# Two-layer trunk: convolution, paged stick-breaking attention, pooling mixer, gated FFN

A Trainium2 kernel in Tile, and a series of changes to it. Each change is traced through the code, then its result is given.

The kernel runs 1024 prompt tokens and 64 sample tokens through two layers, in the token groups `GA` and `GB`, taken together as `GT` in the second layer's mixer. Most large products split fp32 operands into a rounded part and a remainder in float32r and add three matmuls in PSUM. Attention and convolution are generators whose `yield` points let their pieces be written between the projection blocks; `attention` pipelines `s1` to `s4` over 32 units, and `sample` walks 48 steps over paged keys and values. PE multiplies and transposes into PSUM, ACT and DVE evacuate and combine, and SP moves data. Under `tc.manual_schedule()` the written order matters, while Tile supplies the semaphores and gives out slots by tag.

## The inputs

The reference program's inputs, by name, type and shape:

~~~text
x_prompt: float32 [1, 1024, 1024]
x_sample: float32 [8, 8, 1024]
cache_k: float32 [1, 80, 128, 8, 64]
cache_v: float32 [1, 80, 128, 8, 64]
state_conformer: float32 [1, 8, 30, 512]
state_shortconv: float32 [1, 8, 2, 512]
state_pool: float32 [1, 8, 15, 512]
page_table: int32 [8, 8]
norm_mix_g: float32 [2, 1024]
norm_ffn_g: float32 [2, 1024]
norm_final_g: float32 [1024]
w_in_even: float32 [1, 1024, 2560]
conv_a_w: float32 [1, 31, 512]
conv_a_b: float32 [1, 512]
ln_a_g: float32 [1, 512]
ln_a_b: float32 [1, 512]
sb_bias: float32 [1, 8]
w_out_even: float32 [1, 1024, 1024]
w_in_odd: float32 [1, 1024, 2048]
conv_c_w: float32 [1, 3, 512]
pool_w: float32 [1, 4, 128, 128]
pool_scale: float32 [1, 512]
w_out_odd: float32 [1, 1024, 1024]
w_ffn_in: float32 [2, 1024, 5632]
w_ffn_out: float32 [2, 2816, 1024]
~~~

## The kernel

This version passes the check below. Parts that the changes do not touch are left out, as marked.

~~~python
from contextlib import ExitStack
import concourse.bass as bass
import concourse.tile as tile
from concourse import mybir
from concourse._compat import with_exitstack
from concourse.masks import make_identity
F = mybir.dt.float32
FR = mybir.dt.float32r
I32 = mybir.dt.int32
AF = mybir.ActivationFunctionType
OP = mybir.AluOpType
PSUM = bass.MemoryType.PSUM
DRAM = bass.MemoryType.DRAM
D = 1024
SEQ = 1024
NS = 64
T = SEQ + NS
KC = D // 128
FFN = 2816
NF = FFN // 128
CW = 31
EPS = 1e-6
EXT = CW - 1 + SEQ
SCW = 8 + CW - 1
def f32(ap):
    return ap.bitcast(F)
# ... lines 27 to 32 left out
HALF = 512
GA = Grp(0, HALF, (0, 1, 512, 0))
GB = Grp(HALF, T, (0, 2, 288, 0))
GT = Grp(0, T, (0, 1, 512, 0), (1, 2, 288, 512))
# ... lines 37 to 40 left out
def trunk_kernel(ctx, tc, x_prompt, x_sample, cache_k, cache_v, state_conformer, state_shortconv, state_pool,
# ... lines 42 to 46 left out
    consts = ctx.enter_context(tc.tile_pool(name="consts", bufs=1))
    wpool = ctx.enter_context(tc.tile_pool(name="wpool", bufs=3))
    hpool = ctx.enter_context(tc.tile_pool(name="hpool", bufs=1))
    dram = ctx.enter_context(tc.tile_pool(name="dram", bufs=1, space=DRAM))
    ctx.enter_context(tc.manual_schedule())
    x1stack = ExitStack()
    x1p = x1stack.enter_context(tc.tile_pool(name="x1b", bufs=1, side="right"))
    x1 = [x1p.tile([128, 2, GB.n], FR, name=f"x1_{c}") for c in range(KC)]
    gstack = ExitStack()
    tmpbox = [gstack.enter_context(tc.tile_pool(name="tmpg", bufs=4, side="right")), 640]
    def tmp():
        return tmpbox[0].tile([128, tmpbox[1]], F, name="tmp")
    ident = consts.tile([128, 128], F, name="ident")
    make_identity(nc, ident)
    ones = consts.tile([128, 128], F, name="ones")
    dve.memset(ones, 1.0)
    eps = consts.tile([128, 1], F, name="eps")
    dve.memset(eps, EPS)
    par = consts.tile([128, 208], F, name="par")
    CONVW, MIXG, FFNG, FING, CONVB, LNG, LNB, SCWT, PSC = 0, 124, 140, 156, 164, 168, 172, 176, 188
    ss = consts.tile([128, 1152], F, name="ss")
    pool.memset(ss, 0.0)
    rr = consts.tile([128, T], F, name="rr")
    rstd = consts.tile([128, 9], F, name="rstd")
    nw = consts.tile([128, 2, 9], F, name="nw")
    hb = hpool.tile([128, KC, T], F, name="hb")
    park = dram.tile([128, KC, T], F, name="park")
# ... lines 74 to 83 left out
    def add_out(w, g, o):
        seq.append((add_load(w.rearrange("(k p) n -> p k n", p=128)[:, 2 * g:2 * g + 2, o * 512:o * 512 + 512], 2),
                    None, 0))
    def add_ffn(l, plain, both=True):
        for g in range(NF // 2):
            for f in (2 * g, 2 * g + 1):
# ... lines 90 to 103 left out
    EVEN = [(j, c) for c in range(4) for j in (0, 1, 2, 3)] + [(4, c) for c in range(4)]
# ... lines 105 to 111 left out
    ODD = [(j, c) for c in range(4) for j in (3, 1, 2, 0)]
# ... lines 113 to 121 left out
    def w_load(upto):
        while nxt[0] < min(upto, len(loads)) and nxt[0] - 4 not in stage:
            i = nxt[0]
            src, kt = loads[i]
            stage[i] = wpool.tile([128, 1024], F, name="stage", bufs=4)
# ... lines 127 to 132 left out
    def w_split(upto):
        while nxt[1] < min(upto, len(seq)):
# ... lines 135 to 137 left out
            hl = wpool.tile([128, 2, 1024], FR, name="hl", bufs=3)
# ... lines 139 to 145 left out
            else:
                sg, su = stage.get(a), stage.get(b)
                if r == 0:
                    sums["a"], sums["b"] = (sums["p"].tile([128, n], F, name=f"sum{n}") for n in (1024, 512))
# ... lines 150 to 164 left out
                else:
                    while parts_:
                        parts_.pop(0)()
                    if r == 2:
                        sums["c"] = sums["p"].tile([128, 512], F, name="sum_c")
# ... lines 170 to 176 left out
    def w_next(live=0):
# ... lines 178 to 181 left out
        return hls.pop(j)
    def mm3(g, acc, wh, wl, x, first, last):
        for s, (w, xi) in enumerate(((wh, 0), (wh, 1), (wl, 0))):
            for b, (c0, c1) in enumerate(g.blocks):
# ... lines 186 to 188 left out
    def split(dst, src, g=None, on=None):
# ... lines 190 to 192 left out
        else:
            act.activation(dst[:, 0], src, AF.Copy, scale=g)
            dve.scalar_tensor_tensor(dst[:, 1], src, g, f32(dst[:, 0]), op0=OP.mult, op1=OP.subtract)
    def add_squares(g, src, first):
        if first:
            act.activation(ss[:, g.cs], src, AF.Square)
# ... lines 199 to 298 left out
    def low(n=0):
        while len(lowq) > n:
            lowq.pop(0)()
    def prep(g, x, n, gain, squares=False):
        o, i = x[n][:, :, :g.n], hb[:, n, g.cs]
        act.activation(o[:, 0], i, AF.Copy, scale=gain)
# ... lines 305 to 313 left out
        def fin(n, a):
            added(g, hb[:, n, g.cs], a)
            add_squares(g, hb[:, n, g.cs], n == 0)
# ... lines 317 to 337 left out
    def norm_hooks(g, ps, count=D, at=(4, 6)):
# ... lines 339 to 341 left out
        return {at[0]: [fa], at[1]: [lambda: norm_b(g, ps, box["d"])]}
    def out_block(g, a, h, i, hh, first=True, last=True):
        for k in range(2):
            mm3(g, a, h[:, 0, k, i * 128:i * 128 + 128], h[:, 1, k, i * 128:i * 128 + 128], hh[:, k],
                first and k == 0, last and k == 1)
    def out_both(g, accs, hh, fin, slot, ready=lambda: None):
        a, h = {}, {}
        for n0 in (0, 4):
# ... lines 350 to 364 left out
    def run_ffn(g, accs, ps, hidp, x, last, sig=False, slot=lambda: None, forms=None, plain=NF,
                free=lambda: None, hw=None, both=True):
        G = NF // 2
# ... lines 368 to 386 left out
        def to_hid(f):
            if f // 2 not in hid:
                hid[f // 2] = hidp.tile([128, 2, 2, hw or n], FR, name="hid")[:, :, :, :n]
# ... lines 390 to 402 left out
            def fin():
                (dve if both and f == NF - 1 else pool).tensor_tensor(t[:, :n], t[:, :n], u[:, :n], op=OP.mult)
                late.append(lambda: split(dst, t[:, :n]))
# ... lines 406 to 413 left out
        def strassen(f):
# ... lines 415 to 432 left out
            G_, U, P = tmp(), tmp(), tmp()
# ... lines 434 to 486 left out
    pt = consts.tile([1, 64], I32, name="pt")
# ... lines 488 to 490 left out
    brow = consts.tile([128, 2], F, name="brow")
    bh = consts.tile([128, 2, 8], F, name="bh")
    late8 = consts.tile([128, 8], F, name="late8")
    early = consts.tile([128, 8], F, name="early")
    halo = consts.tile([128, 4, CW - 1], F, name="halo")
    ip = consts.tile([128, 8], I32, name="ip")
    ij = consts.tile([128, 8], I32, name="ij")
# ... lines 498 to 511 left out
    x1ap = astack.enter_context(tc.tile_pool(name="x1a", bufs=1, side="right"))
    x1a = [x1ap.tile([128, 2, GA.n], FR, name=f"x1a_{c}") for c in range(KC)]
    pstack = ExitStack()
    mp = pstack.enter_context(tc.tile_pool(name="mp", bufs=2, space=PSUM))
    accstack = ExitStack()
    accbox = {}
    def acc_pool(g, bufs):
        accstack.close()
        accbox["p"] = accstack.enter_context(tc.tile_pool(name=f"acc{g.c0}_{g.n}", bufs=bufs, space=PSUM))
        accbox["g"] = g
    def accs():
        return accbox["p"].tile([128, len(accbox["g"].blocks), 512], F, name="acc")
    def ms():
        return mp.tile([128, 512], F, name="m")
    acc_pool(GA, 3)
    kstack = ExitStack()
    kp_ = kstack.enter_context(tc.tile_pool(name="kpool", bufs=1))
    kall = kp_.tile([128, 4, T], F, name="kall")
# ... lines 530 to 532 left out
    st = ststack.enter_context(tc.tile_pool(name="start", bufs=1, side="right"))
    pr1 = st.tile([128, 128], F, name="pr1")
    pr2 = st.tile([128, 128], F, name="pr2")
# ... lines 536 to 538 left out
    def load_x(hf, t):
        c = slice(hf * 512, hf * 512 + 512)
        xt[hf, t] = st.tile([128, D // 2], F, name="xt", bufs=10)
# ... lines 542 to 610 left out
        def f(a, t=None):
            held["v"] = tmp() if t is None else t
            rescaled(g, held["v"], a)
        return f
    def ev_ag(g, c):
        def f(a, s=None):
            t, s = held.pop("v"), tmp() if s is None else s
            rescaled(g, s, a)
            act.activation(s[:, :g.n], s[:, :g.n], AF.Sigmoid)
            o = aall[:, c]
            pool.tensor_tensor(o[:, g.cs], t[:, :g.n], s[:, :g.n], op=OP.mult)
            def g2():
                if g is GA:
                    act.activation(halo[:, c], o[:, HALF - (CW - 1):HALF], AF.Copy)
                else:
                    crow = rowp["crow"]
                    m = ms()
                    n0 = SEQ - (CW - 1)
                    pe.transpose(m[:T - n0, 0:128], o[:, n0:T], ident)
                    act.activation(crow[:T - n0, c * 128:c * 128 + 128], m[:T - n0, 0:128], AF.Copy)
                    if c == 3:
                        sp.dma_start(conv_p[0, 0], crow[0:CW - 1])
                        for b in range(8):
                            sp.dma_start(conv_s[0, b, CW - 1 - 8:], crow[CW - 1 + 8 * b:CW - 1 + 8 * b + 8])
                glu_done.add((g.c0, c))
            post.append(g2)
        return f
    def rows_out(g, src, dst_p, dst_s, hp):
        kt = tmp().rearrange("p (t c) -> p t c", t=5)
        m = ms()
# ... lines 641 to 649 left out
        if g is GB:
            sp.dma_start(dst_s.rearrange("a b q h d -> (a b q) (h d)")[:, c], kt[:64, 4])
    def ev_q(g, hp):
        return lambda a: scaled(g, qall[:, hp, g.cs], a)
    def ev_k(g, hp):
        def f(a):
            scaled(g, kall[:, hp, g.cs], a)
            post.append(lambda: rows_out(g, kall[:, hp, g.cs], k_p, k_s, hp))
        return f
    def ev_v(g, hp):
        def f(a):
            t = tmp()
            scaled(g, t[:, :g.n], a)
            post.append(lambda: rows_out(g, t, v_p, v_s, hp))
        return f
    OFF = 5
    def conv_a(ep, cp):
        g, last = GA, []
        for c in range(4):
# ... lines 669 to 671 left out
            ext = ep.tile([128, CW - 1 + HALF], F, name="ext")
            a2 = ep.tile([128, HALF], F, name="a2", bufs=2)
            acc = cp.tile([128, 512], F, name="cacc", bufs=2)
            pool.memset(ext[:, 0:CW - 1], 0.0)
            act.activation(ext[:, CW - 1:], a, AF.Copy)
            def otap(j):
                t = a2 if j == 0 else ep.tile([128, HALF], F, name="tapb", bufs=2)
# ... lines 679 to 698 left out
    def conv_b(ep, cp):
        stc = {}
        def load_state(c):
            stc[c] = ep.tile([128, 2, 128], F, name="stc", bufs=2)
# ... lines 703 to 706 left out
        for c in range(4):
            assert (GB.c0, c) in glu_done
            a, s = aall[:, c, HALF:SEQ], tok(aall[:, c, SEQ:T])
            ext = ep.tile([128, CW - 1 + HALF + 8 * SCW], F, name="ext")
            es = ext[:, CW - 1 + HALF:].rearrange("p (b r) -> p b r", b=8)
            acc = cp.tile([128, 512], F, name="cacc")
# ... lines 713 to 722 left out
            taps = par[:, CONVW + c:CONVW + 4 * CW:4][:, None, :].to_broadcast([128, 8, CW])
            def steps(q0):
                p = tmp()[:, 0:16 * CW].rearrange("p (q b j) -> p q b j", q=2, b=8)
                for q in range(2):
                    dve.tensor_tensor(p[:, q], es[:, :, q0 + q:q0 + q + CW], taps, op=OP.mult)
                dve.tensor_reduce(new[:, q0:q0 + 2], p, axis=mybir.AxisListType.X, op=OP.add)
            LATE = 6
            todo = list(range(0, 8, 2))
            new = ep.tile([128, 8, 8], F, name="snew")
            for j in range(CW):
# ... lines 733 to 742 left out
                if j // 2 >= LATE and todo:
                    steps(todo.pop(0))
                yield 1
            act.activation(a, acc, AF.Copy)
            act.activation(s, new.rearrange("p q b -> p b q"), AF.Identity, bias=pc(CONVB + c))
            yield 1
    def conv_norm(g):
# ... lines 750 to 756 left out
        for c in range(5):
            if c < 4:
                dve.tensor_tensor(aall[:, c, cs], aall[:, c, cs], rr[:, cs], op=OP.subtract)
            if c:
                add_squares(g, aall[:, c - 1, cs], c == 1)
            if g is GB or c % 2 or c == 4:
                yield 1
            if g is GB:
# ... lines 765 to 772 left out
        for c in range(5):
            if c < 4:
                dve.tensor_tensor(aall[:, c, cs], aall[:, c, cs], rr[:, cs], op=OP.mult)
            if c:
                y = aall[:, c - 1, cs]
                t = tmp()
                act.activation(t[:, :n], y, AF.Sigmoid, scale=pc(LNG + c - 1), bias=pc(LNB + c - 1))
                act.activation(y, y, AF.Identity, scale=pc(LNG + c - 1), bias=pc(LNB + c - 1))
                dve.tensor_tensor(y, y, t[:, :n], op=OP.mult)
            if g is GB or c % 2 or c == 4:
                yield 1
            if g is GB:
                yield 1
    def attention(g):
        i0, i1 = g.t0, g.t0 + 4
        NKEY = 128 * i1
        units = [(h, i) for h in range(8) for i in range(i1 - 1, i0 - 1, -1)]
        with ExitStack() as es_:
            pa = es_.enter_context(tc.tile_pool(name=f"pa{g.c0}", bufs=1))
            zp = es_.enter_context(tc.tile_pool(name=f"zp{g.c0}", bufs=1, space=PSUM, side="right"))
            op_ = es_.enter_context(tc.tile_pool(name=f"op{g.c0}", bufs=1, space=PSUM, side="right"))
            qz = [pa.tile([128, HALF], FR, name=f"qz{i}") for i in range(2)]
            for i in range(2):
                pool.memset(f32(qz[i][64 - 64 * i:128 - 64 * i]), 0.0)
            kt_, qa, vrow, small = {}, {}, {}, []
            def operands(h):
                hp, hh = divmod(h, 2)
                r, o = slice(hh * 64, hh * 64 + 64), slice(64 - hh * 64, 128 - hh * 64)
                k = kt_[h] = pa.tile([128, NKEY], FR, name="kt", bufs=2)
                q = qa[h] = pa.tile([128, HALF], FR, name="qa", bufs=2)
                ks, qs = kall[r, hp, 0:NKEY], qall[r, hp, g.c0:g.c0 + HALF]
                small.append(lambda: act.activation(k[r], ks, AF.Copy))
                small.append(lambda: act.activation(q[r], qs, AF.Copy))
                for c in range(0, NKEY, 512):
                    small.append(lambda c=c: dve.tensor_tensor(k[o, c:c + 512], ks[:, c:c + 512],
                                                               f32(k[r, c:c + 512]), op=OP.subtract))
                small.append(lambda: act.activation(q[o], qs, AF.Copy))
                small.append(lambda: dve.tensor_tensor(qz[hh][r], qs, f32(q[r]), op=OP.subtract))
            def load_v(h):
                vrow[h] = pa.tile([128, i1, 64], F, name="vrow", bufs=2)
                sp.dma_start(vrow[h], v_p[0, 0].rearrange("(t p) h d -> p t h d", p=128)[:, 0:i1, h])
            bt, qt, wt = {}, {}, {}
            def s1(u):
                h, i = units[u]
                n = 128 * (i + 1)
                nb = 1 if n <= 512 else 2
                w = n // nb
                nm = max(w, 256)
                z = zp.tile([128, 1 if g is GA else 2, 512], F, name="z2")
                for b in range(nb):
                    for s, q in enumerate((qa[h], qz[h % 2])):
                        pe.matmul(z[:, b, :nm], q[:, (i - i0) * 128:(i - i0) * 128 + 128], kt_[h][:, b * w:b * w + nm],
                                  start=s == 0, stop=s == 1)
                q = qt[u] = pa.tile([128, NKEY], F, name="q2", bufs=2)
                be = bt[u] = pa.tile([128, NKEY], F, name="be", bufs=2)
                for o, sgn, bi in ((q, -0.125, 1), (be, 0.125, 0)):
                    act.activation(o[:, :n].rearrange("p (b w) -> p b w", b=nb), z[:, 0:nb, :w], AF.Sigmoid,
                                   scale=sgn, bias=bh[:, bi, h:h + 1])
                pool.memset(be[:, n - 1:n], 0.0)
            def s2(u):
                n = 128 * (units[u][1] + 1)
# ... lines 834 to 841 left out
            def s3(u):
                i = units[u][1]
                be = bt.pop(u)
                w = wt[u] = pa.tile([128, i1, 128], F, name="wt")
                for j0 in range(0, i + 1, 4):
                    n = min(4, i + 1 - j0)
                    m = ms().rearrange("p (j n) -> p j n", j=4)
                    for j in range(n):
                        pe.transpose(m[:, j], be[:, (j0 + j) * 128:(j0 + j) * 128 + 128], ident)
                    act.activation(w[:, j0:j0 + n], m[:, :n], AF.Copy)
            def s4(u):
                h, i = units[u]
                hp, hh = divmod(h, 2)
                w = wt.pop(u)
                o = op_.tile([64, 128], F, name="o2")
                for j in range(i + 1):
                    pe.matmul(o, vrow[h][:, j], w[:, j], start=j == 0, stop=j == i)
                act.activation(qall[hh * 64:hh * 64 + 64, hp, i * 128:i * 128 + 128], o, AF.Copy)
            load_v(0)
            operands(0)
            while small:
                small.pop(0)()
            for _ in range(3):
                yield 1
            for u in range(len(units) + 3):
                if u >= 3:
                    s4(u - 3)
                if 2 <= u < len(units) + 2:
                    s3(u - 2)
                if 1 <= u < len(units) + 1:
                    s2(u - 1)
                if g is GB:
                    yield 1
                if u < len(units):
                    h, r = divmod(u, 4)
                    if r == 0 and h < 7:
# ... lines 878 to 881 left out
                for _ in range(2):
                    if small:
                        small.pop(0)()
                yield 1
    def sample():
        units = [(bp, kb, b2) for bp in range(4) for kb in range(3) for b2 in range(2)]
        kpages = [(2 * bp + b2) * 8 + 3 * kb + i for bp, kb, b2 in units for i in range((3, 3, 2)[kb])]
        NK = 1032
        NB = (384, 384, 264)
        with ExitStack() as es_:
            sa = es_.enter_context(tc.tile_pool(name="sa", bufs=1))
            zp = es_.enter_context(tc.tile_pool(name="zps", bufs=1, space=PSUM, side="right"))
            op_ = es_.enter_context(tc.tile_pool(name="ops", bufs=1, space=PSUM, side="right"))
            kst = {}
            KP = 6
            def load_k(upto):
                while len(kst) < min(upto, 64):
                    j = kpages[len(kst)]
                    kst[j] = sa.tile([128, 512], F, name="kst", bufs=KP)
                    page_to(kst[j], cache_k, j)
            qb = sa.tile([128, 2, 576], FR, name="qb")
            pool.memset(f32(qb), 0.0)
            sel = sa.tile([128, 4, 2, 16], F, name="sel")
            pool.memset(sel, 0.0)
            for i in range(2):
                r = slice(64 * i, 64 * i + 64)
                act.activation(sel[r, :, i], ident[r, r].rearrange("p (h x) -> p h x", h=4), AF.Copy)
            vnew = sa.tile([128, 512], F, name="vnew")
            pool.memset(vnew[64:128], 0.0)
            sp.dma_start(vnew[0:64], v_s.rearrange("a b q h d -> (a b q) (h d)"))
            def fill_q(bp):
                t = qb.rearrange("p b (h x) -> p b h x", h=4)
                for hh in range(2):
                    r = slice(hh * 64, hh * 64 + 64)
                    i = qall[r, :, SEQ + 16 * bp:SEQ + 16 * bp + 16].rearrange("p h (b q) -> p b h q", b=2)
                    o = [t[r, :, :, 64 * s + 8 * hh:64 * s + 8 * hh + 8] for s in range(2)]
                    act.activation(o[0], i, AF.Copy)
                    dve.tensor_tensor(o[1], i, f32(o[0]), op=OP.subtract)
            vst, nv = {}, [0]
            def load_v(upto):
                while nv[0] < min(upto, 32):
                    i = nv[0]
                    nv[0] += 1
                    bp, k = divmod(i, 8)
                    vst[i] = sa.tile([128, 2, 512], F, name="vst", bufs=2)
                    for b2 in range(2):
                        page_to(vst[i][:, b2], cache_v, (2 * bp + b2) * 8 + k)
            z, zs, bet, qf, kth = {}, {}, {}, {}, {}
            def trans(u, pr, i):
                bp, kb, b2 = units[u]
                n = (3, 3, 2)[kb]
                j = (2 * bp + b2) * 8 + 3 * kb
                if i == 0:
                    load_k(kpages.index(j) + n)
                    kth[u, pr] = sa.tile([128, 2, 2, 384], FR, name="kth", bufs=2)
                t = kth[u, pr]
                if True:
                    m = ms()
                    for pg in range(n):
                        pe.transpose(m[:, pg * 128:pg * 128 + 128],
                                     kst[j + pg][:, (2 * pr + i) * 128:(2 * pr + i) * 128 + 128], ident)
                    h = t[:, 0, i, :n * 128]
                    act.activation(h, m[:, :n * 128], AF.Copy)
                    dve.tensor_tensor(t[:, 1, i, :n * 128], m[:, :n * 128], f32(h), op=OP.subtract)
                if i and pr:
                    load_k(kpages.index(j) + n + KP)
                if i and kb == 2:
                    b = 2 * bp + b2
                    new = knew[:, 2 * pr:2 * pr + 2, 8 * b:8 * b + 8]
                    act.activation(t[:, 0, :, 256:264], new, AF.Copy)
                    dve.tensor_tensor(t[:, 1, :, 256:264], new, f32(t[:, 0, :, 256:264]), op=OP.subtract)
            def score(u, pr):
                bp, kb, b2 = units[u]
                if pr == 0:
                    z[u] = zp.tile([128, 512], F, name="z")
# ... lines 957 to 963 left out
            def score_b(u):
                bp, kb, b2 = units[u]
                n = NB[kb]
                zu = z.pop(u)
                if b2 == 0:
                    zs[bp] = sa.tile([128, 384], F, name="zs")
                r = slice(64 * b2, 64 * b2 + 64)
                act.activation(zs[bp][r, :n], zu[64:128, :n], AF.Copy)
                dve.tensor_tensor(zs[bp][r, :n], zu[0:64, :n], zs[bp][r, :n], op=OP.add)
                if b2 == 1:
                    if kb == 0:
                        bet[bp] = sa.tile([128, NK], F, name="bet")
                        qf[bp] = sa.tile([128, NK], F, name="qf")
                    o = 384 * kb
                    act.activation(bet[bp][:, o:o + n], zs[bp][:, :n], AF.Sigmoid, scale=0.125, bias=brow[:, 0:1])
                    act.activation(qf[bp][:, o:o + n], zs[bp][:, :n], AF.Sigmoid, scale=-0.125, bias=brow[:, 1:2])
            wx, wts, osum = {}, {}, {}
            def weights(bp):
                b, q = bet[bp], qf[bp]
                new = q[:, 1024:NK][:, ::-1]
                dve.tensor_tensor(b[:, 1024:], b[:, 1024:], early, op=OP.mult)
                dve.tensor_tensor_scan(new, new, late8[:, ::-1], 1.0, op0=OP.mult, op1=OP.max)
                for c, i in ((slice(512, 1024), q[:, 1024:1025]), (slice(0, 512), q[:, 512:513])):
                    past = q[:, c][:, ::-1]
                    dve.tensor_tensor_scan(past, past, ones[:, 0:1].to_broadcast([128, 512]), i, op0=OP.mult,
                                           op1=OP.mult)
                    yield
            def weights_b(bp):
                b, q = bet[bp], qf.pop(bp)
                dve.tensor_tensor(b[:, 0:NK - 1], b[:, 0:NK - 1], q[:, 1:NK], op=OP.mult)
                wx[bp] = sa.tile([128, 128], F, name="wx")
                dve.memset(wx[bp], 0.0)
                for b2 in range(2):
                    c = 8 * (2 * bp + b2)
                    act.activation(wx[bp][64 * b2:64 * b2 + 64, c:c + 8], b[64 * b2:64 * b2 + 64, 1024:], AF.Copy)
            def weights_t(bp):
                def part(c0, n):
                    if c0 == 0:
                        wts[bp] = sa.tile([128, 9, 128], F, name="wts")
                    t, m = wts[bp], ms()
                    for c in range(n):
                        src = bet[bp][:, (c0 + c) * 128:(c0 + c) * 128 + 128] if c0 < 8 else wx.pop(bp)
                        pe.transpose(m[:, c * 128:c * 128 + 128], src, ident)
                    act.activation(t[:, c0:c0 + n], m[:, :n * 128].rearrange("p (c r) -> p c r", r=128), AF.Copy)
                part(0, 4)
                return [lambda: part(4, 4)], lambda: (part(8, 1), bet.pop(bp))
            def turned(bp):
                first, new = weights_t(bp)
                pvs = [lambda i=i: (pv(i), pv(i + 1)) for i in range(8 * bp, 8 * bp + 8, 2)]
                pvs[0] = lambda f=pvs[0]: (f(), new())
                soon.extend(first)
                pvq.extend(pvs)
            fins = []
            def pv(i):
                bp, k = divmod(i, 8)
                if k == 0:
                    osum[bp] = op_.tile([128, 512], F, name="o")
                o = osum[bp]
                load_v(i + 1)
                for b2 in range(2):
                    r = slice(64 * b2, 64 * b2 + 64)
                    pe.matmul(o[r], wts[bp][:, k, r], vst[i][:, b2], start=k == 0, stop=False)
                vst.pop(i)
                load_v(i + 3)
                if k < 7:
                    return
                for b2 in range(2):
                    r = slice(64 * b2, 64 * b2 + 64)
                    pe.matmul(o[r], wts[bp][:, 8, r], vnew, start=False, stop=True)
                ob = tmp()[:, 0:512]
                act.activation(ob, o, AF.Copy)
                def fin():
                    m = ms()
                    for hp in range(4):
                        pe.matmul(m[:, hp * 32:hp * 32 + 32], ob[:, hp * 128:hp * 128 + 128],
                                  sel[:, hp].rearrange("p b x -> p (b x)"), start=True, stop=True)
                    mv = m[:, 0:128].rearrange("p (h b y q) -> p h b y q", h=4, b=2, y=2)
                    c0 = SEQ + 16 * bp
                    for hh in range(2):
                        r = slice(hh * 64, hh * 64 + 64)
                        act.activation(qall[r, :, c0:c0 + 16].rearrange("p h (b q) -> p h b q", b=2),
                                       mv[r, :, :, hh], AF.Copy)
                fins.append(fin)
            load_k(KP)
            steps = [(u, pr) for u in range(len(units)) for pr in range(2)]
            chain = {}
            pvq, soon = [], []
            fill_q(0)
            load_v(2)
            for _ in range(6):
                yield 1
            for i in range(2):
                trans(*steps[0], i)
                yield 1
            s = 0
            while s < len(steps) or chain or pvq or fins:
                todo = fins[:] + chain.pop(s, [])
                fins.clear()
                for f in todo:
                    f()
                if s + 1 < len(steps):
                    trans(*steps[s + 1], 0)
                if s < len(steps):
                    yield 1 if todo else 2
                if s + 1 < len(steps):
                    trans(*steps[s + 1], 1)
                while soon:
                    soon.pop(0)()
                if s < len(steps):
                    yield 2
                if s < len(steps):
                    u, pr = steps[s]
                    bp, kb, b2 = units[u]
                    score(u, pr)
                    if pr:
                        score_b(u)
                    if (kb, b2, pr) == (2, 1, 1):
                        if bp < 3:
                            fill_q(bp + 1)
# ... lines 1083 to 1085 left out
                            chain.setdefault(s + d, []).append(f)
                        chain.setdefault(s + (4 if bp < 3 else 5), []).append(
                            lambda bp=bp: turned(bp))
                if pvq and (s % 2 == 0 or s >= len(steps)):
                    pvq.pop(0)()
                s += 1
                yield 2
    def in_proj(g, x, first, slot):
        evs = [(ev_av, ev_ag, ev_q, ev_k, ev_v)[j](g, c) for j, c in EVEN]
        for i in range(first, len(evs)):
            h = w_next()
            a = accs()
            if i == first and first:
                box = {}
                block(g, a, h, x, mid=lambda: box.setdefault("d", norm_a(g, ms, D)))
                held_back = a
                continue
            elif i == first + 1 and first:
                block(g, a, h, x)
                norm_b(g, ms, box["d"])
                evs[first](held_back)
                evs[i](a)
                for j in range(2):
                    evs[j](None, raw[j])
            else:
                rest = g is GA and i == len(evs) - 1
                block(g, a, h, x, slot=None if rest else slot)
                flush()
                evs[i](a)
                if rest:
                    continue
            slot()
    phase = {}
    def flow_ab():
        while "start" not in phase:
            yield None
        with tc.tile_pool(name="conv", bufs=1) as ep, \
                tc.tile_pool(name="cacc", bufs=1, space=PSUM, side="right") as cp:
            yield from conv_a(ep, cp)
        yield from conv_norm(GA)
        while "B" not in phase:
            yield None
        yield from attention(GA)
# ... lines 1129 to 1147 left out
    rowp["crow"] = rstack.enter_context(tc.tile_pool(name="crowp", bufs=1, side="right")).tile(
# ... lines 1149 to 1154 left out
    hidp = hstack.enter_context(tc.tile_pool(name="hid0", bufs=2, side="right"))
    knew = hstack.enter_context(tc.tile_pool(name="knewp", bufs=1, side="right")).tile([128, 4, NS], F, name="knew")
    def flow_c():
        yield from attention(GB)
        kstack.close()
        with tc.tile_pool(name="convb", bufs=1) as ep, \
                tc.tile_pool(name="caccb", bufs=1, space=PSUM, side="right") as cp:
            conv, attn = conv_b(ep, cp), sample()
            some, wait = True, False
            while some:
                some = False
                piece = next(attn, 0)
                if piece != 1:
                    wait = not wait
                    if wait or not piece:
                        some = next(conv, 0) != 0
                some = some or piece != 0
# ... lines 1172 to 1177 left out
    run_out(GA, accs, x1, FFNG, slot=bg)
    def last_a(hh):
        drain()
        for o in range(2):
# ... lines 1182 to 1200 left out
    def to_mixer(hh):
        assert not sq and not jobs
        def ready():
            nonlocal x1
            gstack.close()
            r1p = r1stack.enter_context(tc.tile_pool(name="r1", bufs=1, side="right"))
            x1 = [(x1[c], r1p.tile([128, 2, GB.n], FR, name=f"x1t_{c}"), HALF) for c in range(KC)]
            tmpbox[:] = [tstack.enter_context(tc.tile_pool(name="tmps", bufs=3, side="right")), 1152]
        def fin(n, a):
            added(GB, hb[:, n, GB.cs], a)
            sp.dma_start(park[:, n, GB.cs], hb[:, n, GB.cs])
            prep(GB, [x[1] for x in x1], n, pc(MIXG + 8 + n))
            add_squares(GB, hb[:, n, GB.cs], n == 0)
            low(2)
# ... lines 1215 to 1217 left out
    def make_forms(g, fp, gcol):
# ... lines 1219 to 1221 left out
        xs = [fp.tile([128, 3 * w2], F, name=f"xs{k}") for k in range(4)]
        tt = [[fp.tile([128, 2, g.n], FR, name=f"tt{k}_{i}") for i in range(2)] for k in range(4)]
# ... lines 1224 to 1258 left out
    with tc.tile_pool(name="hid0b", bufs=2) as hidp:
        fstack = ExitStack()
        fp = sums["p"] = fstack.enter_context(tc.tile_pool(name="forms", bufs=1))
# ... lines 1262 to 1266 left out
                def f(n=n, x=x1[n]):
                    o, i, gain = x[:, :, :HALF], hb[:, n, GA.cs], pc(MIXG + 8 + n)
                    act.activation(o[:, 0], i, AF.Copy, scale=gain)
                    lowq.append(lambda: dve.scalar_tensor_tensor(o[:, 1], i, gain, f32(o[:, 0]), op0=OP.mult,
                                                                 op1=OP.subtract))
                    low(2)
# ... lines 1273 to 1284 left out
    UX = 15 + SEQ
    with tc.tile_pool(name="mx", bufs=1) as mx:
        st2 = mx.tile([128, 2, 512], F, name="st2")
# ... lines 1288 to 1290 left out
        pws = mx.tile([128, 4, 128], F, name="pws")
        sp.dma_start(pws, pool_w[0].rearrange("g c d -> c g d"))
        pwp = mx.tile([128, 2, 4, 128], FR, name="pwp")
# ... lines 1294 to 1296 left out
        rowc = mx.tile([128, 512], F, name="rowc")
        rowu = mx.tile([128, 512], F, name="rowu")
        cur = {}
        def ev_gb(c):
            def f(a):
                t = tmp()
                scaled(GT, t[:, :T], a)
                dve.tensor_tensor(hb[:, c], hb[:, c], t[:, :T], op=OP.mult)
            return f
        def ev_gc(c):
            def f(a):
                cur["gc"] = tmp()
                scaled(GT, cur["gc"][:, :T], a)
            return f
        def ev_xv(c):
            def f(a):
                t = tmp()
                scaled(GT, t[:, :T], a)
                g = cur.pop("gc")
                def f2():
                    pool.tensor_tensor(g[:, :T], g[:, :T], t[:, :T], op=OP.mult)
                    ext = mx.tile([128, 2 + SEQ + 80], F, name="ext1")
                    es = ext[:, 2 + SEQ:].rearrange("p (b r) -> p b r", b=8)
                    pool.memset(ext[:, 0:2], 0.0)
                    act.activation(ext[:, 2:2 + SEQ], g[:, 0:SEQ], AF.Copy)
                    act.activation(es[:, :, 2:], tok(g[:, SEQ:T]), AF.Copy)
                    m = ms()
                    pe.transpose(m[:, 0:16], st2[:16, 0, c * 128:c * 128 + 128], ident[:16, :16])
                    act.activation(es[:, :, 0:2], m[:, 0:16].rearrange("p (b r) -> p b r", b=8), AF.Copy)
                    def rows():
                        m = ms()
                        pe.transpose(m[:66, 0:128], g[:, SEQ - 2:T], ident)
                        act.activation(rowc[:66, c * 128:c * 128 + 128], m[:66, 0:128], AF.Copy)
                        if c == 3:
                            sp.dma_start(sc_p[0, 0], rowc[0:2])
                            for b in range(8):
                                sp.dma_start(sc_s[0, b], rowc[2 + 8 * b + 6:2 + 8 * b + 8])
                    post.append(rows)
                    y = hb[:, c]
                    for j in range(3):
                        w = pc(SCWT + j * 4 + c)
                        for o, i in ((y[:, 0:SEQ], ext[:, j:j + SEQ]), (tok(y[:, SEQ:T]), es[:, :, j:j + 8])):
                            if j == 0:
                                dve.tensor_scalar(o, i, w, None, op0=OP.mult)
                            else:
                                dve.scalar_tensor_tensor(o, i, w, o, op0=OP.mult, op1=OP.add)
                post.append(f2)
            return f
        def ev_u(c):
            def f(a):
                t = tmp()
                scaled(GT, t[:, :T], a)
                def f2():
                    ux = mx.tile([128, UX + 8 * 23], F, name="ux")
                    us = ux[:, UX:].rearrange("p (b r) -> p b r", b=8)
                    pool.memset(ux[:, 0:15], 0.0)
                    act.activation(ux[:, 15:UX], t[:, 0:SEQ], AF.Copy)
                    act.activation(us[:, :, 15:], tok(t[:, SEQ:T]), AF.Copy)
                    m = ms()
                    pe.transpose(m[:, 0:120], st2[:120, 1, c * 128:c * 128 + 128], ident[:120, :120])
                    act.activation(us[:, :, 0:15], m[:, 0:120].rearrange("p (b r) -> p b r", b=8), AF.Copy)
                    m = ms()
                    pe.transpose(m[:79, 0:128], t[:, SEQ - 15:T], ident)
                    act.activation(rowu[:79, c * 128:c * 128 + 128], m[:79, 0:128], AF.Copy)
                    if c == 3:
                        sp.dma_start(pool_p[0, 0], rowu[0:15])
                        for b in range(8):
                            sp.dma_start(pool_s[0, b, 7:15], rowu[15 + 8 * b:15 + 8 * b + 8])
                    e = mx.tile([128, UX + 8 * 23], F, name="e")
                    n = UX + 8 * 23
                    dve.tensor_tensor(e[:, 1:n], ux[:, 1:n], ux[:, 0:n - 1], op=OP.add)
                    bufs = [e, ux]
                    lo = 1
                    for d in range(c):
                        s, o = bufs
                        sh = 2 << d
                        dve.tensor_tensor(o[:, lo + sh:n], s[:, lo + sh:n], s[:, lo:n - sh], op=OP.add)
                        lo += sh
                        bufs = [o, s]
                    s = bufs[0]
                    w = 2 << c
                    ssm = s[:, UX:].rearrange("p (b r) -> p b r", b=8)
                    pl = t
                    dve.scalar_tensor_tensor(pl[:, w:SEQ], s[:, 15 + w:UX], 1.0 / w, t[:, w:SEQ], op0=OP.mult,
                                             op1=OP.subtract)
                    dve.scalar_tensor_tensor(tok(pl[:, SEQ:T]), ssm[:, :, 15:], 1.0 / w, tok(t[:, SEQ:T]),
                                             op0=OP.mult, op1=OP.subtract)
                    dve.tensor_tensor(s[:, 15:15 + w], s[:, 15:15 + w], rcnt[:, 0:w], op=OP.mult)
                    dve.tensor_tensor(pl[:, 0:w], s[:, 15:15 + w], t[:, 0:w], op=OP.subtract)
                    pp = mx.tile([128, 2, T], FR, name="pp")
                    split(pp, pl[:, :T])
                    def mixed(blocks):
                        for c0, c1 in blocks:
                            m = ms()
                            for s_, (wi, xi) in enumerate(((0, 0), (0, 1), (1, 0))):
                                pe.matmul(m[:, :c1 - c0], pwp[:, wi, c], pp[:, xi, c0:c1], start=s_ == 0,
                                          stop=s_ == 2)
                            act.activation(hb[:, 4 + c, c0:c1], m[:, :c1 - c0], AF.Copy, scale=pc(PSC + c))
                    def f3():
                        mixed(GT.blocks[:2])
                        post.append(lambda: mixed(GT.blocks[2:]))
                    post.append(f3)
                post.append(f2)
            return f
        evs = [(ev_gb, ev_gc, ev_xv, ev_u)[j](c) for j, c in ODD]
        KS = [4, 5, 6, 7, 0, 1, 2, 3]
# ... lines 1403 to 1409 left out
    xp = x1h.enter_context(tc.tile_pool(name="x1h", bufs=1))
    W2 = GB.n // 2
    b2 = [xp.tile([128, 2, GB.n], FR, name=f"b2_{k}") for k in range(4)]
    b1 = [xp.tile([128, 2, W2], FR, name=f"b1_{k}") for k in range(4)]
    tstack.close()
    tmpbox[:] = [tstack.enter_context(tc.tile_pool(name="tmpo", bufs=2, side="right")), 576]
    acc_pool(GB, 3)
    fstack = ExitStack()
    sums["p"] = fstack.enter_context(tc.tile_pool(name="sums1", bufs=1))
# ... lines 1419 to 1433 left out
    def forms_a(ep):
        for _ in range(3):
            yield 1
        dg = norm_a(GA, ms, D, ep.tile([128, 1024], F, name="fa"))
# ... lines 1438 to 1442 left out
        for k in range(4):
            fa, fb = (ep.tile([128, 1024], F, name=n) for n in ("fa", "fb"))
# ... lines 1445 to 1477 left out
    with tc.tile_pool(name="fab", bufs=1) as ep:
# ... lines 1479 to 1491 left out
    fp = fstack.enter_context(tc.tile_pool(name="forms1", bufs=1))
    tmpbox[:] = [ystack0.enter_context(tc.tile_pool(name="tmph", bufs=4, side="right")), 640]
    hidp1 = ystack0.enter_context(tc.tile_pool(name="hid1", bufs=2, side="right"))
    xs = [fp.tile([128, 2 * GB.n], F, name=f"xs{k}") for k in range(4)]
    L, R = slice(0, W2), slice(W2, GB.n)
# ... lines 1497 to 1510 left out
    def free_a():
# ... lines 1512 to 1518 left out
        def last_part(k):
            if k == 0:
                rest_b["t"] = hidp1.tile([128, 2, 2, GB.n], FR, name="hid").rearrange(
                    "p a s (b n) -> p (a s) b n", b=2)
            piece(rest_b["t"][:, k], parts_b(k)[3])
        def job(k):
# ... lines 1525 to 1527 left out
            t3 = b12 if k > 1 else fp.tile([128, W2], F, name="t3", bufs=2)
# ... lines 1529 to 1546 left out
    def channel1(g, last, side, free, plain, x):
# ... lines 1548 to 1550 left out
        def slot():
# ... lines 1552 to 1557 left out
            elif turn[0] % 3 == 0:
                if g is GA or wj[0] > j0 + 2 * plain + 2:
                    next(side, 0)
        def end(hh):
            if g is GB:
                for _ in side:
# ... lines 1564 to 1566 left out
        run_ffn(g, accs, ms, hidp1, x, end, slot=slot, forms=dict(form_views(g.n // 2), ready=ready), plain=plain,
                free=free, hw=GB.n, both=g is GA)
    def last_a1(hh):
        out_both(GA, accs, hh, lambda n, a: added(GA, hb[:, n, GA.cs], a), go_on)
        assert not seam
# ... lines 1572 to 1574 left out
    def rows_a():
        gh = []
        for i in range(2):
            gh.append(fp.tile([128, 2 * GB.n], F, name=f"xs{2 + i}")[:, 0:512])
# ... lines 1579 to 1586 left out
        for t in range(4):
            for i in range(2):
# ... lines 1589 to 1591 left out
                y = fp.tile([128, 2 * GB.n], F, name=f"xs{i}")[:, 0:512]
# ... lines 1593 to 1597 left out
    YB = ((0, 256), (256, 576))
    def to_y(hh):
        accstack.close()
        yp = ystack.enter_context(tc.tile_pool(name="yp", bufs=1))
        blkp = ystack.enter_context(tc.tile_pool(name="blkp", bufs=6, space=PSUM))
        y = yp.tile([128, 5, D], F, name="y")
        gall = yp.tile([128, D], F, name="gall")
        sp.dma_start(gall, bass.AP(tensor=norm_final_g.tensor, offset=norm_final_g.offset, ap=[[0, 128], [1, D]]))
        h0, h1 = w_next(), w_next(1)
        def item(q):
            blk, n = divmod(q, 8)
            c0, c1 = YB[blk]
            a = blkp.tile([128, 512], F, name="blk")[:, :c1 - c0]
# ... lines 1611 to 1655 left out
        LAG = 2
# ... lines 1657 to 1674 left out
_INS = ['x_prompt', 'x_sample', 'cache_k', 'cache_v', 'state_conformer', 'state_shortconv', 'state_pool', 'page_table',
        'norm_mix_g', 'norm_ffn_g', 'norm_final_g', 'w_in_even', 'conv_a_w', 'conv_a_b', 'ln_a_g', 'ln_a_b', 'sb_bias',
        'w_out_even', 'w_in_odd', 'conv_c_w', 'pool_w', 'pool_scale', 'w_out_odd', 'w_ffn_in', 'w_ffn_out']
_OUTS = [((1, 1024, 1024), 'float32'), ((8, 8, 1024), 'float32'),
# ... lines 1679 to 1683 left out
def kernel(**inputs):
# ... lines 1685 to 1691 left out
    for name in _INS:
        a = _np.ascontiguousarray(inputs[name])
        arrays[f"in_{name}_dram"] = a
        args.append(nc.dram_tensor(f"in_{name}_dram", a.shape, _mybir.dt.from_np(a.dtype), kind="ExternalInput").ap())
    for i, (shape, dtype) in enumerate(_OUTS):
        dt = _mybir.dt.from_np(_np.dtype(dtype))
        args.append(nc.dram_tensor(f"out_{i}_dram", shape, dt, kind="ExternalOutput").ap())
# ... lines 1699 to 1703 left out
~~~

## The check

Each version is built for the chip and then run in the instruction-level simulator with its race detector on. The run must end, and the outputs must be finite and agree with the reference within bounds. A version can fail by a data race (a PSUM bank conflict among them), a semaphore race, a deadlock, NaN or inf, wrong values, a read of memory that it has not written, or a refusal by the build. The simulator fills memory that was never written with NaN and refuses most reads of bytes that still belong to an earlier tile. Tile gives a tile its slot at its first write; tiles of one tag take their slots in the order in which the code first writes them, while other ready work may be reordered; a deadlock over slots is found when the kernel is built.

## Change 1, to the kernel above

~~~diff
--- before.py
+++ after.py
@@ -791,9 +791,7 @@
             pa = es_.enter_context(tc.tile_pool(name=f"pa{g.c0}", bufs=1))
             zp = es_.enter_context(tc.tile_pool(name=f"zp{g.c0}", bufs=1, space=PSUM, side="right"))
             op_ = es_.enter_context(tc.tile_pool(name=f"op{g.c0}", bufs=1, space=PSUM, side="right"))
-            qz = [pa.tile([128, HALF], FR, name=f"qz{i}") for i in range(2)]
-            for i in range(2):
-                pool.memset(f32(qz[i][64 - 64 * i:128 - 64 * i]), 0.0)
+            qz = pa.tile([128, HALF], FR, name="qz")
             kt_, qa, vrow, small = {}, {}, {}, []
             def operands(h):
                 hp, hh = divmod(h, 2)
@@ -807,7 +805,7 @@
                     small.append(lambda c=c: dve.tensor_tensor(k[o, c:c + 512], ks[:, c:c + 512],
                                                                f32(k[r, c:c + 512]), op=OP.subtract))
                 small.append(lambda: act.activation(q[o], qs, AF.Copy))
-                small.append(lambda: dve.tensor_tensor(qz[hh][r], qs, f32(q[r]), op=OP.subtract))
+                small.append(lambda: dve.tensor_tensor(qz[r], qs, f32(q[r]), op=OP.subtract))
             def load_v(h):
                 vrow[h] = pa.tile([128, i1, 64], F, name="vrow", bufs=2)
                 sp.dma_start(vrow[h], v_p[0, 0].rearrange("(t p) h d -> p t h d", p=128)[:, 0:i1, h])
@@ -820,8 +818,9 @@
                 nm = max(w, 256)
                 z = zp.tile([128, 1 if g is GA else 2, 512], F, name="z2")
                 for b in range(nb):
-                    for s, q in enumerate((qa[h], qz[h % 2])):
-                        pe.matmul(z[:, b, :nm], q[:, (i - i0) * 128:(i - i0) * 128 + 128], kt_[h][:, b * w:b * w + nm],
+                    r = slice(h % 2 * 64, h % 2 * 64 + 64)
+                    for s, (q, k) in enumerate(((qa[h], kt_[h]), (qz[r], kt_[h][r]))):
+                        pe.matmul(z[:, b, :nm], q[:, (i - i0) * 128:(i - i0) * 128 + 128], k[:, b * w:b * w + nm],
                                   start=s == 0, stop=s == 1)
                 q = qt[u] = pa.tile([128, NKEY], F, name="q2", bufs=2)
                 be = bt[u] = pa.tile([128, NKEY], F, name="be", bufs=2)
@@ -842,7 +841,7 @@
             def s3(u):
                 i = units[u][1]
                 be = bt.pop(u)
-                w = wt[u] = pa.tile([128, i1, 128], F, name="wt")
+                w = wt[u] = pa.tile([128, i1 - u % 2, 128], F, name=f"wt{u % 2}")
                 for j0 in range(0, i + 1, 4):
                     n = min(4, i + 1 - j0)
                     m = ms().rearrange("p (j n) -> p j n", j=4)
@@ -1017,25 +1016,25 @@
             def pv(i):
                 bp, k = divmod(i, 8)
                 if k == 0:
-                    osum[bp] = op_.tile([128, 512], F, name="o")
+                    osum[bp] = op_.tile([128, 256], F, name="o")
                 o = osum[bp]
                 load_v(i + 1)
-                for b2 in range(2):
-                    r = slice(64 * b2, 64 * b2 + 64)
-                    pe.matmul(o[r], wts[bp][:, k, r], vst[i][:, b2], start=k == 0, stop=False)
+                for t in range(4):
+                    r, c = slice(32 * t, 32 * t + 32), slice(256 * (t % 2), 256 * (t % 2) + 256)
+                    pe.matmul(o[r], wts[bp][:, k, r], vst[i][:, t // 2, c], start=k == 0, stop=False)
                 vst.pop(i)
                 load_v(i + 3)
                 if k < 7:
                     return
-                for b2 in range(2):
-                    r = slice(64 * b2, 64 * b2 + 64)
-                    pe.matmul(o[r], wts[bp][:, 8, r], vnew, start=False, stop=True)
-                ob = tmp()[:, 0:512]
+                for t in range(4):
+                    r, c = slice(32 * t, 32 * t + 32), slice(256 * (t % 2), 256 * (t % 2) + 256)
+                    pe.matmul(o[r], wts[bp][:, 8, r], vnew[:, c], start=False, stop=True)
+                ob = tmp()[:, 0:256]
                 act.activation(ob, o, AF.Copy)
                 def fin():
                     m = ms()
                     for hp in range(4):
-                        pe.matmul(m[:, hp * 32:hp * 32 + 32], ob[:, hp * 128:hp * 128 + 128],
+                        pe.matmul(m[:, hp * 32:hp * 32 + 32], ob[:, hp % 2 * 128:hp % 2 * 128 + 128],
                                   sel[:, hp].rearrange("p b x -> p (b x)"), start=True, stop=True)
                     mv = m[:, 0:128].rearrange("p (h b y q) -> p h b y q", h=4, b=2, y=2)
                     c0 = SEQ + 16 * bp
@@ -1063,13 +1062,17 @@
                     f()
                 if s + 1 < len(steps):
                     trans(*steps[s + 1], 0)
-                if s < len(steps):
-                    yield 1 if todo else 2
+                if pvq and not soon and (s % 2 or s >= len(steps)):
+                    pvq.pop(0)()
+                if todo and s < len(steps):
+                    yield 1
                 if s + 1 < len(steps):
                     trans(*steps[s + 1], 1)
                 while soon:
                     soon.pop(0)()
                 if s < len(steps):
+                    if not todo:
+                        yield 2
                     yield 2
                 if s < len(steps):
                     u, pr = steps[s]
@@ -1086,8 +1089,6 @@
                             chain.setdefault(s + d, []).append(f)
                         chain.setdefault(s + (4 if bp < 3 else 5), []).append(
                             lambda bp=bp: turned(bp))
-                if pvq and (s % 2 == 0 or s >= len(steps)):
-                    pvq.pop(0)()
                 s += 1
                 yield 2
     def in_proj(g, x, first, slot):
~~~

This change reduces `qz` to one tile whose second score matmul contracts 64 partitions, splits `wt` into two tags, cuts `pv` into four 32-partition matmuls with 256 columns, and moves the `pvq` pop and a yield. Two things are to be checked: whether `qz[r]` and `kt_[h][r]` hold the current head's written rows, and whether each 32-row block of `o` holds the columns that `sel` later picks.

`operands(h)` writes `k[r]`, `q[r]` and then `qz[r]` through the list `small`, where `r` starts at `hh * 64`. `s1` slices both operands of its second matmul at `h % 2 * 64`, the same half, so 64 rows of query remainder meet 64 rows of rounded key. The rows left out were zeros in the old `qz`. Consecutive heads write opposite halves, so the current head's rows stand. Even units need at most `i1` blocks of `wt0` and odd units at most `i1 - 1` of `wt1`, the sizes given.

`sel` picks, for pair `hp`, rows 64\*b2 + 16\*hp onward. They lie in block t = 2\*b2 + hp//2, which used `vst[i][:, t // 2, c]` from column 256\*(hp//2); `hp % 2 * 128` completes 128\*hp. Each block is one quadrant, and the Trainium skill's PSUM page confines a start's clearing to the quadrants written.

`turned(bp)` runs at step 12\*bp+15 for bp < 3. `not soon` skips that step's pop, `part(4, 4)` runs, and pops follow at steps 17, 19, 21 and 23 for bp = 0, before `turned(1)` writes the next `wts` at 27; bp = 1 and bp = 2 repeat this twelve and twenty-four steps later. For bp = 3, step 52 skips its pop likewise and steps 53 to 56 pop.

Verdict: it passes the check.

Result: the version passed the check.

## Change 2, on top of change 1

~~~diff
--- before.py
+++ after.py
@@ -851,11 +851,14 @@
             def s4(u):
                 h, i = units[u]
                 hp, hh = divmod(h, 2)
-                w = wt.pop(u)
-                o = op_.tile([64, 128], F, name="o2")
-                for j in range(i + 1):
-                    pe.matmul(o, vrow[h][:, j], w[:, j], start=j == 0, stop=j == i)
-                act.activation(qall[hh * 64:hh * 64 + 64, hp, i * 128:i * 128 + 128], o, AF.Copy)
+                ws = wt.pop(u - 1), wt.pop(u)
+                o = op_.tile([128, 128], F, name="o2")
+                for j in range(i + 2):
+                    for b in range(2 if j <= i else 1):
+                        pe.matmul(o[64 * b:64 * b + 64], vrow[h][:, j], ws[b][:, j], start=j == 0, stop=j == i + 1 - b)
+                for b in range(2):
+                    c = (i + 1 - b) * 128
+                    act.activation(qall[hh * 64:hh * 64 + 64, hp, c:c + 128], o[64 * b:64 * b + 64], AF.Copy)
             load_v(0)
             operands(0)
             while small:
@@ -863,7 +866,7 @@
             for _ in range(3):
                 yield 1
             for u in range(len(units) + 3):
-                if u >= 3:
+                if u >= 3 and u % 2 == 0:
                     s4(u - 3)
                 if 2 <= u < len(units) + 2:
                     s3(u - 2)
@@ -1071,8 +1074,6 @@
                 while soon:
                     soon.pop(0)()
                 if s < len(steps):
-                    if not todo:
-                        yield 2
                     yield 2
                 if s < len(steps):
                     u, pr = steps[s]
@@ -1089,6 +1090,8 @@
                             chain.setdefault(s + d, []).append(f)
                         chain.setdefault(s + (4 if bp < 3 else 5), []).append(
                             lambda bp=bp: turned(bp))
+                if pvq and (s % 2 == 0 or s >= len(steps)):
+                    pvq.pop(0)()
                 s += 1
                 yield 2
     def in_proj(g, x, first, slot):
~~~

This change makes `s4` handle two units at once in a 128-partition `o2`, calls it only on even `u`, drops one yield in `sample`, and adds a second place that pops `pvq`, at the end of even steps and of every step from 48 on. Two things are to be checked: whether each `s4` reads both `wt0` and `wt1` before either tag is written again, and whether `wts[bp]` is filled before every `pv` that reads it.

`s4` runs at `u` = 4, 6, ..., 34 and receives units 1, 3, ..., 31. It pops `wt[u - 1]`, held in `wt0`, and `wt[u]`, held in `wt1`. In an even loop trip, `s4(u - 3)` stands before `s3(u - 2)`, which writes `wt0`; `wt1` is written in the following odd trip. Both reads therefore precede both rewrites. Units descend in `i`, four per head, so the pair is blocks `i + 1` and `i` of one head, matching `c = (i + 1 - b) * 128`. The halves of `o` occupy quadrants 0-1 and 2-3; the Trainium skill's PSUM page makes such accumulation groups independent.

For bp = 0, `turned` runs at step 15: `part(0, 4)` is immediate, the middle pop is held by `not soon`, and `part(4, 4)` runs in that step. Step 15 is odd, so its end pops nothing. Pops come at the end of 16, middle of 17, end of 18 and middle of 19. The first includes `part(8, 1)`, and block 8 is read only when `k` is 7. For bp = 3, step 52 empties `soon` before its end pop. Every read block is filled.

Verdict: it passes the check.

Result: the version passed the check.

## Change 3, to the kernel above

~~~diff
--- before.py
+++ after.py
@@ -1011,8 +1011,7 @@
                 first, new = weights_t(bp)
                 pvs = [lambda i=i: (pv(i), pv(i + 1)) for i in range(8 * bp, 8 * bp + 8, 2)]
                 pvs[0] = lambda f=pvs[0]: (f(), new())
-                soon.extend(first)
-                pvq.extend(pvs)
+                pvq.extend(first + pvs)
             fins = []
             def pv(i):
                 bp, k = divmod(i, 8)
@@ -1047,7 +1046,7 @@
             load_k(KP)
             steps = [(u, pr) for u in range(len(units)) for pr in range(2)]
             chain = {}
-            pvq, soon = [], []
+            pvq = []
             fill_q(0)
             load_v(2)
             for _ in range(6):
@@ -1067,8 +1066,6 @@
                     yield 1 if todo else 2
                 if s + 1 < len(steps):
                     trans(*steps[s + 1], 1)
-                while soon:
-                    soon.pop(0)()
                 if s < len(steps):
                     yield 2
                 if s < len(steps):
~~~

This change removes the `soon` list and places the `part(4, 4)` call at the head of `pvq`, ahead of the `pv` calls. Two things are to be checked: whether `part(4, 4)` fills `wts[bp][:, 4:8]` before any `pv` reads it, and whether the last read of `bet[bp]` comes before `score_b` first writes the next `bet` tile.

`pvq.extend(first + pvs)` keeps `part(4, 4)` ahead of all four `pv` pairs, and `pvq.pop(0)` takes them in order. Blocks 4 to 7 of `wts[bp]` would be written before `pv` reads them, so that place holds.

`turned(0)` is due at step 11 + 4 = 15. Before step 48 pops require an even `s`, so `part(4, 4)` now falls at the end of step 16. Step 15 is unit 7, `pr` 1, with `kb` 0 and `b2` 1: its `score_b` first writes `bet[1]`. Tag `bet` has one slot, and `bet[0]` still owes the reads of `part(4, 4)`.

ACT stops at that `bet` write. Step 16 next writes two `m` tiles on PE, in `trans(*steps[s + 1], 0)` and `trans(*steps[s + 1], 1)`. Their `act.activation(h, m[:, :n * 128], AF.Copy)` reads stand behind the blocked write in ACT's order, kept by `tc.manual_schedule()`. `mp` has two slots, both held, so PE stops at `part(4, 4)`'s transpose, wanting a third. Those transposes are what would release `bet[0]`. ACT waits on PE and PE on ACT: a deadlock.

Verdict: it deadlocks.

Result: the version deadlocked.

~~~text
DeadlockException: Deadlock detected!
Tile bet_6724 (needed by I-6726, InstActivation from kernel.py::978) is waiting for a slot of tag 'bet' (without tag= or offset=, a tile's tag is its name) of pool 'sa' (bufs=1); all of that tag's slots are held by bet_5907.
Tile m_6806 (needed by I-6807, InstMatmult from kernel.py::1006) is waiting for a slot of tag 'm' (without tag= or offset=, a tile's tag is its name) of pool 'mp' (bufs=2); all of that tag's slots are held by m_6738, m_6754.
Tile stage_6902 (needed by I-6903, InstDMACopy from kernel.py::127) is waiting for a slot of tag 'stage' (without tag= or offset=, a tile's tag is its name) of pool 'wpool' (bufs=4); all of that tag's slots are held by stage_6533, stage_6605, stage_6708, stage_6825.
[cut]
~~~

## Change 4, to the kernel above

~~~diff
--- before.py
+++ after.py
@@ -864,7 +864,7 @@
             for _ in range(3):
                 yield 1
             for u in range(len(units) + 3):
-                if u >= 3:
+                if u >= 3 and u % 2 == 0:
                     s4(u - 3)
                 if 2 <= u < len(units) + 2:
                     s3(u - 2)
~~~

This change calls `s4(u - 3)` only when `u` is even and leaves the body of `s4` and the single `wt` tag as they were. Two things are to be checked: whether the attention output of every unit in `units` reaches `qall`, and whether each `wt` tile has had all its reads before `s3` writes the next one.

`units` has 8 heads times 4 blocks, 32 entries, and the loop runs `u` from 0 to 34. The new condition admits `u` = 4, 6, ..., 34, so `s4(u - 3)` receives 1, 3, ..., 31. The body still does a single `w = wt.pop(u)` and one copy to `qall` at `i * 128`. The sixteen even units never reach it. Within each head `i` counts down from `i1 - 1`, so the even units are blocks 3 and 1 for `GA`, and 7 and 5 for `GB`.

Before attention, `ev_q` fills `qall` through `scaled(g, qall[:, hp, g.cs], a)`, and `s4` is where attention overwrites those queries. For every head, prompt tokens of blocks 1, 3, 5 and 7 therefore keep query values where the attention output belongs, and the later projection takes them as such.

On the `wt` tag, an admitted `s4(u - 3)` reads the tile that `s3` wrote one trip earlier and precedes this trip's `s3(u - 2)`. Tiles of even units have no reader. Slots are safe, but half of the prompt's attention is missing, so the values are wrong.

Verdict: it gives wrong values.

Result: the version gave wrong values.

~~~text
output 0 (1, 1024, 1024): relative error 3.669e-01 (under 2e-2 is asked for); farthest at (0, 709, 280): 2.729196310043335 for -61.3773078918457
output 1 (8, 8, 1024): relative error 1.939e-06 (under 2e-2 is asked for); farthest at (2, 1, 555): 70.04468536376953 for 70.0448989868164
output 2 (1, 1, 1024, 8, 64): relative error 5.969e-07 (under 2e-2 is asked for); farthest at (0, 0, 728, 6, 41): 3.383089065551758 for 3.383082389831543
output 3 (1, 1, 1024, 8, 64): relative error 5.961e-07 (under 2e-2 is asked for); farthest at (0, 0, 407, 6, 52): 2.8467471599578857 for 2.846740961074829
output 4 (1, 8, 8, 8, 64): relative error 5.943e-07 (under 2e-2 is asked for); farthest at (0, 3, 0, 4, 40): -1.6641676425933838 for -1.6641733646392822
[cut]
~~~

## Change 5, to the kernel above

~~~diff
--- before.py
+++ after.py
@@ -1067,8 +1067,8 @@
                     yield 1 if todo else 2
                 if s + 1 < len(steps):
                     trans(*steps[s + 1], 1)
-                while soon:
-                    soon.pop(0)()
+                if pvq:
+                    pvq.pop(0)()
                 if s < len(steps):
                     yield 2
                 if s < len(steps):
~~~

This change replaces the loop that empties `soon` in the middle of a `sample` step with one pop from `pvq`, keeping the pop at the step's end. Two things are to be checked: whether `ob` keeps its slot until `fin` reads it under the new pop order, and whether all nine blocks of `wts[bp]` are written before the `pv` calls read them.

`pv` writes `ob` when `k` is 7 and appends `fin` to `fins`. The next step copies `fins` into `todo` and runs it first. For bp = 0, `turned` is due at step 15; pops then fall in the middle of 15, the middle and end of 16, and the middle of 17. `ob` is written at 17 and read at 18, and its tile keeps the slot until that read. This place holds.

`weights_t` runs `part(0, 4)` at once and returns `part(4, 4)` in `first`, which `turned` puts in `soon` by `soon.extend(first)`. The deleted loop was the consumer of `soon`; nothing in `sample` pops that list now. `part(8, 1)` still runs inside `pvs[0]`. Blocks 0 to 3 and 8 of `wts[0]` are written, and blocks 4 to 7 are not.

Step 15 consumes blocks 0 and 1, and the middle of step 16 consumes 2 and 3. At the end of step 16 `pv(4)` uses `wts[bp][:, k, r]` with `k` = 4, bytes that this tile never received. The simulator refuses the read; on a chip, leftover data would become attention weights.

Verdict: it reads memory that it has not written, or goes out of bounds.

Result: the version read memory that it had not written, or went out of bounds.

~~~text
RuntimeError: Attempt to read data for sbuf tensor wts_6672 (id: 657) accessed memory that's potentially conflicting with
  - wt_5213 (line 845, id: 531)
~~~
